# A change to a kernel

A Trainium2 kernel in raw Bass. Each change is traced through the code before it is run; then its result is given, and at the end why.

## The inputs

From the reference program:

~~~python
D_MODEL = 1024
BATCH = 1
SEQ = 512
DEPTH = 2
N_MIXERS = 2
SB_HEADS = 16
SB_HEAD_DIM = D_MODEL // SB_HEADS
Q_BLOCK = 128
HG_EXPAND = 128
HG_HEADS = D_MODEL // HG_EXPAND
HG_KEY_DIM = HG_EXPAND
HG_VAL_DIM = D_MODEL // HG_HEADS
HG_CHUNK = 64
D_FF = 4 * D_MODEL
N_SB = (DEPTH + N_MIXERS - 1) // N_MIXERS
N_HG = DEPTH // N_MIXERS
EPS = 1e-6
CHUNK = 64
CONV_K = 4
GLA_HEADS = 4
GLA_DK = 64
GLA_DV = 128
GLA_QK = GLA_HEADS * GLA_DK
GLA_WIDTH = GLA_HEADS * GLA_DV
GLA_GATE_RANK = 16
GLA_GATE_TEMP = 16.0
DIFF_HEADS = 4
DIFF_DH = 64
DIFF_DV = 2 * DIFF_DH
DIFF_QK = DIFF_HEADS * 2 * DIFF_DH
DIFF_WIDTH = DIFF_HEADS * DIFF_DV
MIX_WIDTH = GLA_WIDTH + DIFF_WIDTH
GLA_CONV_WIDTH = 2 * GLA_QK + GLA_WIDTH
SPLIT_SIZES = (GLA_QK, GLA_QK, GLA_WIDTH, GLA_GATE_RANK, GLA_WIDTH,
               DIFF_QK, DIFF_QK, DIFF_WIDTH, DIFF_WIDTH)
IN_WIDTH = 2 * GLA_QK + 2 * GLA_WIDTH + GLA_GATE_RANK + 2 * DIFF_QK + 2 * DIFF_WIDTH
_drawn_inputs = setup_inputs
def setup_inputs(seed=0):
    out = dict(first_inputs(seed))
    for name, value in second_inputs(seed + 1).items():
        if name != "x":
            out[name + "_2"] = value
    return out
def setup_inputs(seed=0):
    import zlib
    import numpy as np
    out = dict(_drawn_inputs(seed))
    spreads = {}
    factors = {'norm_gains': 2.988,
     'sb_q_gain': 8.0,
     'sb_k_gain': 8.0,
     'hg_norm_gain': 8.0,
     'b_ada_2': 3.701,
     'norm_g_2': 8.0,
     'w_gk_2': 3.286,
     'b_gk_2': 8.0,
     'gla_norm_g_2': 8.0,
     'qn_g_2': 8.0,
     'kn_g_2': 8.0,
     'lam_q1_2': 8.0,
     'lam_k1_2': 8.0,
     'lam_q2_2': 6.952,
     'lam_k2_2': 8.0,
     'diff_norm_g_2': 8.0}
    for name, (base, spread) in spreads.items():
        noise = np.random.default_rng([zlib.crc32(name.encode()), seed]).standard_normal(out[name].shape)
        drawn = base * np.exp(spread * noise) if base else spread * noise
        out[name] = __import__('jax').numpy.asarray(drawn.astype(out[name].dtype))
    for name, factor in factors.items():
        out[name] = (out[name] * factor).astype(out[name].dtype)
    return out
~~~

## The kernel

This version passes the check below. Parts that the changes do not touch are left out, as marked.

~~~python
import math
from contextlib import ExitStack
import numpy as np
import concourse.bass as bass
from concourse import mybir
P = 128
SEQ = 512
D_MODEL = 1024
KT = D_MODEL // P
ST = SEQ // P
D_FF = 4 * D_MODEL
FH = D_FF // 2 // P
# ... lines 13 to 16 left out
DH = 64
# ... lines 18 to 51 left out
M_ONES, M_HEADS, M_ID, M_KEEP = range(4)
N_MATS = M_KEEP + ST
LEVELS = [64, 32, 16, 8, 4, 2, 1]
NL = len(LEVELS) + 1
def vector_columns():
    at, n = {}, 0
    for name, width in [("ng00", KT), ("ng01", KT), ("ng10", KT), ("ng11", KT), ("qg", 1), ("kg", 1), ("hgg", 1),
                        ("c", KT)]:
        at[name] = n
        n += width
    for l in range(2):
        for name, width in [("norm_g", KT), ("b_ada", MOD_TILES), ("conv", 4 * KT), ("b_gk", 2), ("gla_g", 1),
                            ("qn", 1), ("kn", 1), ("diff_g", 1), ("lam", 4)]:
            at[f"{name}{l}"] = n
            n += width
    return at, n
VC, NVEC = vector_columns()
class At:
    def __init__(self, rep, j=None, body=0):
        if isinstance(j, int):
            rep, j = rep + j * body, None
        self.rep, self.j, self.body = rep, j, body
    def __add__(self, k):
        return At(self.rep + k, self.j, self.body)
    def of(self, mul, add=0):
        v = self.rep * mul + add
        return v if self.j is None else self.j * (self.body * mul) + v
# ... lines 79 to 81 left out
    def map(self, mul, add=0):
        return At(self.rep * mul + add, self.j, self.body * mul)
def build_program(nc, stream, ada_w, x_in, vecs_in, mats_in, lvmask_in, wgk_in, y_out):
    with ExitStack() as ctx:
        def sb(name, shape, dt):
            return ctx.enter_context(nc.sbuf_tensor(name, shape, dt))
        def psum(name, shape):
            return ctx.enter_context(nc.psum_tensor(name, shape, F32))
        def sem(name):
            return ctx.enter_context(nc.semaphore(name))
        x = sb("x", [P, KT, SEQ], F32)
        h_hi = sb("h_hi", [P, KT, SEQ], F32R)
        h_lo = sb("h_lo", [P, KT, SEQ], F32R)
        raw = sb("raw", [P, RAW, KT, P], F32)
        w_hi = sb("w_hi", [P, 2, KT, P], F32R)
        w_lo = sb("w_lo", [P, 2, KT, P], F32R)
        a_hi0 = sb("a_hi0", [P, KT, SEQ], F32R)
        a_lo0 = sb("a_lo0", [P, KT, SEQ], F32R)
        vecs = sb("vecs", [P, NVEC], F32)
        mats = sb("mats", [P, N_MATS, P], F32)
        lvmask = sb("lvmask", [P, NL, P], I32)
        mod = sb("mod", [P, 2, MOD_TILES], F32)
# ... lines 104 to 109 stand in the diff
            pass
        scr2 = sb("scr2", [P, 16, SEQ], F32)
        def a_hi(k):
            return a_hi0[:, k] if k < KT else a_hi1[:, k - KT]
        def a_lo(k):
            return a_lo0[:, k] if k < KT else a_lo1[:, k - KT]
        ps_g = [psum(f"ps_g{i}", [P, SEQ]) for i in range(2)]
        ps_zt = ctx.enter_context(nc.psum_tensor("ps_zt", [P, 4, SEQ], F32))
        ps_z, ps_t = [ps_zt[:, i] for i in range(3)], ps_zt[:, 3]
        ps_o = psum("ps_o", [P, SEQ])
        ps_s = psum("ps_s", [P, SEQ])
        vecs_in_sem, mats_in_sem, late_in = sem("vecs_in_sem"), sem("mats_in_sem"), sem("late_in")
        x_in_sem = [sem(f"x_in{k}") for k in range(KT)]
        raw_in = [sem(f"raw_in{i}") for i in range(RAW)]
        whi_ready = sem("whi_ready")
        wlo_ready = sem("wlo_ready")
        tile_used = sem("tile_used")
        x_ready = sem("x_ready")
        xsq_ready = sem("xsq_ready")
        acc_ready = sem("acc_ready")
        acc_zero = sem("acc_zero")
        nstat_ready = sem("nstat_ready")
        nln_done = sem("nln_done")
        nrstd_ready = sem("nrstd_ready")
        h_tmp = sem("h_tmp")
# ... lines 135 to 141 stand in the diff
        def ev(name):
            if name not in s:
                s[name] = sem(name)
            return s[name]
        def vec(name, k=0):
            return vecs[:, VC[name] + k:VC[name] + k + 1]
        def raw_slot(t):
            return t.rep % (RAW - 1) if t.rep < T_ATT_O else (t.rep - T_ATT_O) % RAW
        def raw_count(t):
            if t.rep < T_ATT_O:
                ring, before, n = RAW - 1, 0, t.rep
            else:
                ring, n = RAW, t.rep - T_ATT_O
                before = T_ATT_O // (RAW - 1) if raw_slot(t) < RAW - 1 else 0
            v = 16 * (before + n // ring + 1)
            return v if t.j is None else t.j * (16 * (t.body // ring)) + v
        def split_hi(act, t):
            act.wait_ge(raw_in[raw_slot(t)], raw_count(t))
            if t.rep >= 2:
                act.wait_ge(tile_used, t.of(1, -1))
            nc.scalar.activation(w_hi[:, t.rep % 2], raw[:, raw_slot(t)], ACT.Copy).then_inc(whi_ready, 1)
        def split_lo(pool, t):
            pool.wait_ge(whi_ready, t.of(1, 1))
            pool.wait_ge(wlo_ready, t.v)
            for i in range(0, KT, 2):
                ks = slice(i, i + 2)
                ins = nc.gpsimd.tensor_tensor(w_lo[:, t.rep % 2, ks], raw[:, raw_slot(t), ks],
                                              w_hi[:, t.rep % 2, ks].bitcast(F32), ALU.subtract)
            ins.then_inc(wlo_ready, 1)
        def split_lo_dve(dve, t):
            dve.wait_ge(whi_ready, t.of(1, 1))
            dve.wait_ge(wlo_ready, t.v)
            nc.vector.tensor_tensor(w_lo[:, t.rep % 2], raw[:, raw_slot(t)], w_hi[:, t.rep % 2].bitcast(F32),
                                    ALU.subtract).then_inc(wlo_ready, 1)
        def gemm(pe, t, o, rhs, kts, first, last, waits=None, free=None):
# ... lines 177 to 180 left out
            for n, (k, kk) in enumerate(kts):
                if waits is not None:
                    waits(pe, k, 0)
                nc.tensor.matmul(bank[:], w_hi[:, t.rep % 2, kk], rhs(k)[0], start=(first and n == 0), stop=False)
            for k, kk in kts:
                if waits is not None:
# ... lines 187 to 195 left out
            return h_hi[:, k], h_lo[:, k]
        def a_rhs(k):
            return a_hi(k), a_lo(k)
        ALL = [(k, k) for k in range(KT)]
        H1, H2 = ALL[:KT // 2], ALL[KT // 2:]
        def absolute(dst, src):
            return nc.vector.tensor_scalar(dst.bitcast(I32), src.bitcast(I32), 0x7FFFFFFF, None, ALU.bitwise_and)
        def early_hi(act, n, k, gain):
            act.activation(h_hi[:, k], x[:, k], ACT.Copy, scale=gain(k)).then_inc(hhi_ready, 1)
        def early_lo(dve, n, k, gain):
            dve.wait_ge(hhi_ready, KT * n + k + 1)
            nc.vector.scalar_tensor_tensor(h_lo[:, k], x[:, k], gain(k), h_hi[:, k].bitcast(F32), ALU.mult,
                                           ALU.subtract).then_inc(h_ready, 1)
        def rstd_act(act, n, power=-0.5):
            act.wait_ge(nstat_ready, n + 1)
            act.activation(rstd_x, ps_s[:], ACT.Ln, bias=small[:, 0:1], scale=1.0 / D_MODEL).then_inc(nln_done, 1)
            act.wait_ge(nln_done, n + 1)
            act.activation(rstd_x, rstd_x, ACT.Exp, scale=power).then_inc(nrstd_ready, 1)
        def clear_acc(dve, n):
            dve.wait_ge(nstat_ready, n + 1)
            nc.vector.memset(acc[:], 0.0).then_inc(acc_zero, 1)
            dve.wait_ge(acc_zero, n + 2)
        rstd_x = scr[:, 16]
# ... lines 219 to 224 stand in the diff
            nc.tensor.matmul(ps_s[:], mats[:, M_ONES], acc[:], start=True, stop=True).then_inc(nstat_ready, 1)
        def norm_act(act, n, shift):
            rstd_act(act, n)
            for k in range(KT):
                act.wait_ge(h_tmp, KT * (n - 4) + k + 1)
                act.activation(h_hi[:, k], tmp_x[k % 2], ACT.Identity, bias=shift(k)).then_inc(hhi_ready, 1)
        def norm_dve(dve, n, gain, shift, tiles_before):
            dve.wait_ge(nrstd_ready, n + 1)
            nc.vector.memset(acc[:], 0.0).then_inc(acc_zero, 1)
            dve.wait_ge(tile_used, tiles_before)
            for k in range(KT):
                if k >= 2:
                    lo_part(dve, n, k - 2, shift)
                dve.wait_ge(h_ready, KT * n + max(k - 1, 0))
                nc.vector.scalar_tensor_tensor(tmp_x[k % 2], x[:, k], gain(k), rstd_x, ALU.mult,
                                               ALU.mult).then_inc(h_tmp, 1)
            lo_part(dve, n, KT - 2, shift)
            lo_part(dve, n, KT - 1, shift)
            dve.wait_ge(acc_zero, n + 2)
        def lo_part(dve, n, k, shift):
            dve.wait_ge(hhi_ready, KT * n + k + 1)
            hi = h_hi[:, k].bitcast(F32)
            nc.vector.scalar_tensor_tensor(h_lo[:, k], tmp_x[k % 2], shift(k), hi, ALU.add,
                                           ALU.subtract).then_inc(h_ready, 1)
# ... lines 249 to 251 left out
        def resid_dve(dve, t, d, r, q, gate=None, squares=True, down=False, nxt=None):
# ... lines 253 to 259 left out
            elif gate is None:
# ... lines 261 to 271 left out
        def square_act(act, d, r, q, nxt=None):
# ... lines 273 to 277 left out
            act.activation(xsq[q.rep % 2], x[:, d.v], ACT.Square).then_inc(xsq_ready, 1)
        def prologue_act(act):
            c3 = small[:, 16:24]
            act.wait_ge(matr_ready, 3)
# ... lines 282 to 285 left out
            act.activation(c3, small[:, 24:32], ACT.Exp).then_inc(csil_act, 1)
        def blocks(ap, n):
            return ap.rearrange("p (b n) -> p b n", n=n)
        class Unit:
            def __init__(self, name, mat, width, sq, rstd):
                self.mat, self.width, self.sq, self.rstd = mat, width, sq, rstd
                self.sq_ready, self.stat_ready = sem(name + "_sq_ready"), sem(name + "_stat_ready")
                self.ln_done, self.rstd_ready = sem(name + "_ln_done"), sem(name + "_rstd_ready")
            def act_square(self, act, n, src):
                if n.rep:
                    act.wait_ge(self.stat_ready, n.v)
                act.activation(self.sq, src, ACT.Square).then_inc(self.sq_ready, 1)
            def pe_stat(self, pe, n):
                pe.wait_ge(self.sq_ready, n.of(1, 1))
                if n.rep:
                    pe.wait_ge(self.ln_done, n.v)
                nc.tensor.matmul(ps_s[:], mats[:, self.mat], self.sq, start=True,
                                 stop=True).then_inc(self.stat_ready, 1)
            def act_rstd(self, act, n, used, k):
                act.wait_ge(self.stat_ready, n.of(1, 1))
                if n.rep:
                    act.wait_ge(used, k)
                act.activation(self.rstd, ps_s[:], ACT.Ln, bias=small[:, 0:1],
# ... lines 309 to 314 stand in the diff
                self.src_ready, self.turned, self.done = (sem(name + "_src_ready"), sem(name + "_turned"),
                                                          sem(name + "_done"))
            def pe(self, pe, n, src, ready=None, free=None):
                pe.wait_ge(*(ready or (self.src_ready, n.of(1, 1))))
                if n.rep:
                    pe.wait_ge(self.done, n.v)
                if free:
                    pe.wait_ge(*free)
                for i in range(ST):
                    ins = nc.tensor.transpose(self.bank[:, i * P:(i + 1) * P], src[:, i * P:(i + 1) * P],
                                              mats[:, M_ID])
                ins.then_inc(self.turned, 1)
            def dve(self, dve, n, dst):
                dve.wait_ge(self.turned, n.of(1, 1))
                nc.vector.tensor_copy(dst, self.bank[:]).then_inc(self.done, 1)
        class LogSig:
            def __init__(self, name, buf):
                self.buf = buf
                self.abs_ready, self.exp_done = sem(name + "_abs_ready"), sem(name + "_exp_done")
                self.ln_ready, self.ready = sem(name + "_ln_ready"), sem(name + "_ready")
            def dve_abs(self, dve, n, src):
                if n.rep:
                    dve.wait_ge(self.ready, n.v)
                absolute(self.buf, src).then_inc(self.abs_ready, 1)
# ... lines 339 to 343 left out
            def dve_min(self, dve, n, src, dst):
                dve.wait_ge(self.ln_ready, n.of(1, 1))
                return nc.vector.scalar_tensor_tensor(dst, src, 0.0, self.buf, ALU.min,
                                                      ALU.subtract).then_inc(self.ready, 1)
# ... lines 348 to 354 left out
        att_unit = Unit("att", M_HEADS, DH, sq_b, rstd_b)
# ... lines 356 to 364 left out
        def att_z(pe, a, j):
# ... lines 366 to 371 left out
            for h in range(2):
                rows = slice(DH * h, DH * h + DH)
# ... lines 374 to 376 left out
        def att_wt(pe, a, j):
            pe.wait_ge(wexp_ready, unit(a, j, 1))
            for h in range(2):
                for i in range(j + 1):
                    ins = nc.tensor.transpose(z_bank[Z_SIDE[j]][:, h, P * i:P * i + P], e_b[j][:, h, P * i:P * i + P],
                                              mats[:, M_ID])
            ins.then_inc(wt_turned, 1)
        def att_pv(pe, b):
# ... lines 385 to 387 left out
            for i in range(ST):
                for h in range(2):
                    ins = nc.tensor.matmul(ps_o[DH * h:DH * h + DH, P * i:SEQ],
                                           vtok[b.rep % 2][:, P * i + DH * h:P * i + DH * h + DH],
# ... lines 392 to 394 left out
        def att_pe(pe, g, a, b):
# ... lines 396 to 411 left out
            if waits:
                norm_pe(pe, 0)
                nc.tensor.matmul(ps_t[:, 0:4], mats[:, M_ONES], sml[:, 52:56], start=True, stop=True
# ... lines 415 to 418 left out
            if g: att_unit.pe_stat(pe, g.map(2))
# ... lines 420 to 426 left out
            if g: att_unit.pe_stat(pe, g.map(2, 1))
# ... lines 428 to 455 left out
        def att_act(act, g, a, b):
# ... lines 457 to 467 left out
            if g:
# ... lines 469 to 473 left out
                att_unit.act_square(act, g.map(2), qn[g.rep % 2])
# ... lines 475 to 478 left out
            if g:
                act.wait_ge(au_ready, t.of(1, 2))
                att_unit.act_square(act, g.map(2, 1), kn[g.rep % 2])
# ... lines 482 to 490 left out
        def att_unit_dve(dve, a, j):
# ... lines 492 to 497 left out
            keep = mats[:, M_KEEP:M_KEEP + ST].rearrange("p i t -> p (i t)")[:, SEQ - w:SEQ]
# ... lines 499 to 502 left out
            nc.vector.tensor_tensor(e[:, :, 0:w], z, e[:, :, 0:w], ALU.subtract).then_inc(arg_ready, 1)
# ... lines 504 to 508 left out
        def att_olo_dve(dve, b):
            dve.wait_ge(ohi_ready, b.of(1, 1))
            nc.vector.tensor_tensor(a_lo0[:, b.v], ps_o[:], a_hi0[:, b.v].bitcast(F32),
                                    ALU.subtract).then_inc(olo_ready, 1)
# ... lines 513 to 587 left out
        ada_in = [sem(f"ada_in{i}") for i in range(ADA)]
# ... lines 589 to 610 left out
        def modulation_dve(dve, i):
            slot = i.rep % ADA
            dve.wait_ge(ada_in[slot], (i.rep // ADA + 1) * 16 if i.j is None else i.j * 16 + (i.rep // ADA * 16 + 16))
# ... lines 614 to 620 left out
        def modulation_pe(pe, i, col):
            pe.wait_ge(ada_part, i.of(1, 1))
            nc.tensor.matmul(ps_t[:, bass.ds(col.v, 1)], ada_sum[:, i.rep % ADA], mats[:, M_ONES, 0:1], start=True,
# ... lines 624 to 650 left out
        def ffn_act(act, m, T, n, R, Q, nxt=None):
            for half in range(2):
                for quarter in (2 * half, 2 * half + 1):
                    dst = a_hi0 if quarter % 2 == 0 else a_hi1
                    for j in quarter_loop(act, m, quarter):
                        for k in range(4):
# ... lines 657 to 671 left out
                            act.activation(dst[:, At(k, j, 4).v], r_b[k % 2], ACT.Square).then_inc(ahi_ready, 1)
# ... lines 673 to 695 left out
        def ffn_dve(dve, m, T, n, R, Q, nxt=None):
            dve.wait_ge(nrstd_ready, n + 1)
            clear_acc(dve, n)
            for half in range(2):
                for quarter in (2 * half, 2 * half + 1):
                    hi, lo = (a_hi0, a_lo0) if quarter % 2 == 0 else (a_hi1, a_lo1)
                    for j in quarter_loop(dve, m, quarter):
                        for k in range(4):
# ... lines 704 to 713 left out
                            nc.vector.tensor_tensor(lo[:, at], s_b[k % 2], hi[:, at].bitcast(F32),
                                                    ALU.subtract).then_inc(a_ready, 1)
# ... lines 716 to 735 left out
        h_ls, h_turn, h_unit = LogSig("h_ls", ls_b), Turn("h_v", ps_t), Unit("h_unit", M_ONES, P, hsq_b, hrstd_b)
# ... lines 737 to 745 left out
        ORDER_HG = [NL - 1] + list(range(NL - 1))
# ... lines 747 to 800 left out
        def hg_pe(pe, g, a, b):
# ... lines 802 to 814 left out
            if b: h_unit.pe_stat(pe, b)
# ... lines 816 to 868 left out
        def hg_act(act, g, a, b):
# ... lines 870 to 875 left out
            if b:
                act.wait_ge(hpv_ready, b.of(1, 1))
                act.wait_ge(holo_ready, b.v)
                h_unit.act_square(act, b, ps_o[:])
# ... lines 880 to 904 left out
        def hg_front_dve(dve, g, part, stage=0):
# ... lines 906 to 928 left out
            if part == 0:
# ... lines 930 to 934 left out
                nc.vector.tensor_tensor(kf_b, lf_b, bank, ALU.subtract).then_inc(hkf_ready, 1)
# ... lines 936 to 938 left out
                for i in range(ST):
                    ts = slice(P * i, P * i + P)
                    nc.vector.tensor_tensor_scan(bb[par][:, ts], mats[:, M_ONES], lf_b[:, ts], 0.0, ALU.mult,
# ... lines 942 to 944 left out
                nc.vector.tensor_tensor(cc[par], bb[par], kf_b, ALU.subtract).then_inc(hc_ready, 1)
# ... lines 946 to 979 left out
        def hg_sel_dve(dve, a, n):
# ... lines 981 to 986 left out
            dst, src, mask = blocks(sd_b, P), blocks(ps_z[n % 3][:], P), lvmask[:, ORDER_HG[n]]
            shape = [P, ST, P]
            if n:
                w = LEVELS[ORDER_HG[n]]
                dst, src = (v.rearrange("p i (b n) -> p i b n", n=2 * w)[:, :, :, w:2 * w] for v in (dst, src))
                mask, shape = blocks(mask, 2 * w)[:, :, w:2 * w], [P, ST, P // (2 * w), w]
            nc.vector.copy_predicated(dst, mask.unsqueeze(1).to_broadcast(shape), src).then_inc(hsel_done, 1)
        def hg_dve(dve, g, a, b):
# ... lines 995 to 1019 left out
            if b:
                dve.wait_ge(hohi_ready, b.of(1, 1))
                nc.vector.tensor_tensor(a_lo0[:, b.v], ot_b, a_hi0[:, b.v].bitcast(F32),
                                        ALU.subtract).then_inc(holo_ready, 1)
# ... lines 1024 to 1043 left out
        def hg_d_pool(pool, a, l):
# ... lines 1045 to 1047 left out
            if l == 7:
                n = SEQ // P - 1
                nc.gpsimd.tensor_tensor(blocks(d[:, 0:n * P], P), blocks(c[:, 0:n * P], P),
                                        b[:, P - 1:n * P:P].unsqueeze(2).to_broadcast([P, n, P]),
                                        ALU.subtract).then_inc(hdk_ready, 1)
# ... lines 1053 to 1056 left out
            nc.gpsimd.tensor_tensor(d[:, :, w:2 * w], b[:, :, w:2 * w], ref, ALU.subtract).then_inc(hd_ready, 1)
            nc.gpsimd.tensor_tensor(d[:, :, 0:w], c[:, :, 0:w], ref, ALU.subtract).then_inc(hdk_ready, 1)
# ... lines 1059 to 1061 left out
        ITEMS = [("gla", p) for p in range(GLA_PAIRS)] + [("diff", h) for h in range(DIFF_HEADS)]
        FIRST_TILE = {it: 1 + 6 * it[1] if it[0] == "gla" else 1 + 6 * GLA_PAIRS + 4 * it[1] for it in ITEMS}
        OWN = {"gla": {}, "diff": {1: [("evac", 0)], 2: [("stat", "q")], 3: [("evac", 1)], 4: [("stat", "k")],
                                   5: [("evac", 2)], 6: [("turn", "v")], 7: [("evac", 3)],
                                   8: [("ln", 3), ("evac2", 3), ("exp", 3)], 9: [("evac3", 3)]}}
        for _c in range(4):
            OWN["gla"].setdefault(2 * _c + 1, []).extend([("taps", _c), ("evac", _c)])
# ... lines 1069 to 1071 left out
        for _i in (1, 3, 5, 7, 9):
            OWN["gla"][_i].sort(key=lambda s: ("taps", "evac2", "evac").index(s[0]))
        for _c in range(4, 6):
            OWN["gla"].setdefault(2 * _c + 1, []).append(("evac", _c))
            OWN["gla"].setdefault(2 * _c + 2, []).extend([("ln", _c), ("evac2", _c), ("exp", _c)])
            OWN["gla"].setdefault(2 * _c + (3 if _c == 4 else 2), []).insert(0 if _c == 4 else 3, ("evac3", _c))
        BACK = {("gla", "gla"): {0: [("decay",)], 1: [("decay2",)], 2: [("turn", 0)], 4: [("turn", 1)],
                                 6: [("turn", "k")], 8: [("update",)], 10: [("read",), ("square", 0)],
                                 11: [("stat", 0), ("square", 1)], 12: [("olo", 0)], 13: [("stat", 1)],
                                 14: [("olo", 1)]},
                ("gla", "diff"): {0: [("decay",)], 1: [("decay2",), ("turn", 0)], 2: [("turn", 1)],
                                  3: [("turn", "k")], 4: [("update",)], 6: [("read",), ("square", 0)],
                                  7: [("stat", 0), ("square", 1)], 8: [("olo", 0)], 9: [("stat", 1)],
                                  10: [("olo", 1)]},
                ("diff", "diff"): {0: [("scores", 0)], 1: [("scores", 1)], 2: [("attn", 0), ("scores", 2)],
                                   4: [("attn", 1), ("scores", 3)], 5: [("attn", 2)], 7: [("attn", 3)],
                                   8: [("pv",), ("square", "o")], 9: [("stat", "o")], 10: [("olo", "o")]}}
        DRAIN = [[(0, 0, 3)], [(1, 0, 3)], [(0, 3, 5)], [(1, 3, 4)], [(1, 4, 5)], [(0, 5, 6)], [],
                 [], [(1, 5, 6), (0, 6, 7)], [(1, 6, 7)]]
        def schedule():
# ... lines 1092 to 1094 left out
            for it in ITEMS + [None]:
                n = 0 if it is None else (12 if it[0] == "gla" else 8)
# ... lines 1097 to 1103 left out
                if before:
                    back = BACK[before[0], it[0] if it else "diff"]
# ... lines 1106 to 1111 left out
                if it is None:
# ... lines 1113 to 1116 left out
                            steps += [("out",) + d for d in DRAIN[i]]
                before = it
            return steps
        STEPS = schedule()
        STATS = [s[1:] for s in STEPS if s[0] == "stat"]
        TURNS = [s[1:] for s in STEPS if s[0] == "turn"]
        SWISH = [s[1:] for s in STEPS if s[0] == "evac3"]
        SILUS = [s if s[0] == "gate" else s[1:] for s in STEPS if s[0] == "gate" or s[1:] in SWISH and s[0] == "evac"]
        def nth(order, key, l):
            return At(l * len(order) + order.index(key))
        def swish_n(c, it, l):
            return l * len(SWISH) + SWISH.index((c, it)) + 1
        def item_n(it, l, per=1):
            return (l * (GLA_PAIRS if it[0] == "gla" else DIFF_HEADS) + it[1]) * per
        def parity(it):
            return ITEMS.index(it) % 2
        res = [[scr[:, 6 * i + k] for k in range(6)] for i in range(2)]
        cv_b, bls_b, gx_b, glr_b = [scr[:, 12], scr[:, 13]], scr[:, 14], scr[:, 15], scr[:, 16]
        gb_b = [scr2[:, 0], scr2[:, 1]]
        bsq_b, brstd_b, bot_b, bvT_b = (scr2[:, 2 + i] for i in range(4))
        dec_b, ktok_b, vtok_b = scr2[:, 6], scr2[:, 7], [scr2[:, 8], scr2[:, 9]]
        st_b = scr2[:, 10:12].rearrange("p a s -> p (a s)")
# ... lines 1139 to 1145 stand in the diff
        glr_ready, gate_ready, gx_ready, gb_ready = ev("glr_ready"), ev("gate_ready"), ev("gx_ready"), ev("gb_ready")
        gdec_ready, gdec_exp, gdec_end, gk_ready = ev("gdec_ready"), ev("gdec_exp"), ev("gdec_end"), ev("gk_ready")
        gu_ready, gs_ready, go_ready = ev("gu_ready"), ev("gs_ready"), ev("go_ready")
        ds_ready, dmask_ready, dmax_ready, dneg_ready, dexp_ready = (ev("ds_ready"), ev("dmask_ready"),
                                                                     ev("dmax_ready"), ev("dneg_ready"), ev("dexp_ready"))
        drec_ready, dscale_ready, dp_ready, dattn_ready, dturned, dat_ready, dpv_ready = (
            ev("drec_ready"), ev("dscale_ready"), ev("dp_ready"), ev("dattn_ready"), ev("dturned"), ev("dat_ready"),
            ev("dpv_ready"))
        bog_ready, bohi_ready, bolo_ready = ev("bog_ready"), ev("bohi_ready"), ev("bolo_ready")
        N_BACK = 2 * GLA_PAIRS + DIFF_HEADS
        def out_n(it, m, l):
            return l * N_BACK + (2 * it[1] + m if it[0] == "gla" else 2 * GLA_PAIRS + it[1])
        def reader(tile, l):
            if tile == 0:
                return glr_ready, l + 1
            if tile < FIRST_TILE["diff", 0]:
                p, c = divmod(tile - 1, 6)
                if c < 4:
                    return cv_done, (l * GLA_PAIRS + p) * 12 + 3 * c + 3
                return bres_ready, swish_n(c, ("gla", p), l)
            h, c = divmod(tile - FIRST_TILE["diff", 0], 4)
            if c < 2:
                return bstd_used, nth(STATS, ("qk"[c], ("diff", h)), l).v + 1
            if c == 2:
                return dv_ready, item_n(("diff", h), l) + 1
            return bres_ready, swish_n(c, ("diff", h), l)
        def stat_src(name, it, l):
            t = T_B2 + l * B2_TILES + FIRST_TILE[it]
            if name in ("q", "k"):
                return ps_g[(t + "qk".index(name)) % 2], M_HEADS, DH
            return (ps_z[2] if name == 1 else ps_o), M_ONES, P
        def conv_tile(c, it):
            return {0: it[1], 1: 2 + it[1], 2: 4 + 2 * it[1], 3: 5 + 2 * it[1]}[c]
        def silu_src(c, it, l):
            return cv_b[c % 2] if it[0] == "gla" and c < 4 else ps_g[(T_B2 + l * B2_TILES + FIRST_TILE[it] + c) % 2][:]
        def b2_pe(pe, l):
            T = T_B2 + l * B2_TILES
            for s in STEPS:
                it = s[-1]
                if s[0] == "gemm":
                    tile, half = s[1], s[2]
                    gemm(pe, At(T + tile), T + tile, h_rhs, H2 if half else H1, not half, bool(half),
                         h_waits(4 + l) if tile == 0 else None,
                         reader(tile - 2, l) if tile >= 2 and not half else None)
                elif s[0] == "gate":
                    p = s[1]
                    pe.wait_ge(glr_ready, l + 1)
                    pe.wait_ge(late_in, 32)
                    nc.tensor.matmul(ps_z[p][:], wgk[:, l, P * p:P * p + P], glr_b[0:GATE_RANK], start=True,
                                     stop=True).then_inc(gate_ready, 1)
                elif s[0] == "out":
                    d, k0, k1 = s[1:]
                    tile = B2_TILES - KT + d
                    gemm(pe, At(T + tile), T + tile, a_rhs, ALL[k0:k1], k0 == 0, False,
# ... lines 1200 to 1210 stand in the diff
                    if s[1] == "k":
                        pe.wait_ge(gk_ready, item_n(it, l) + 1)
                    elif s[1] in (0, 1):
                        pe.wait_ge(bres_ready, swish_n(2 + s[1], it, l))
                    else:
                        pe.wait_ge(dv_ready, item_n(it, l) + 1)
                    if n.v:
                        pe.wait_ge(b_turn.done, n.v)
                    for i in range(ST):
                        ts = slice(P * i, P * i + P)
                        ins = nc.tensor.transpose(ps_t[:, ts], src[:, ts], mats[:, M_ID])
                    ins.then_inc(b_turn.turned, 1)
                elif s[0] == "update":
                    pe.wait_ge(b_turn.done, nth(TURNS, ("k", it), l).v + 1)
                    for c in range(NCH):
                        r = slice(CHUNK * (c % 2), CHUNK * (c % 2) + CHUNK)
                        for m in range(2):
                            ins = nc.tensor.matmul(
                                ps_z[c % 2][DH * m:DH * m + DH, P * (c // 2):P * (c // 2) + P],
                                ktok_b[r, P * (c // 2) + DH * m:P * (c // 2) + DH * m + DH],
                                vtok_b[m][r, P * (c // 2):P * (c // 2) + P], start=True, stop=True,
                                skip_group_check=True)
                    ins.then_inc(gu_ready, 1)
                elif s[0] == "read":
# ... lines 1235 to 1238 left out
                    for c in range(NCH):
                        cs = slice(CHUNK * c, CHUNK * c + CHUNK)
                        for m in range(2):
                            r = slice(DH * m, DH * m + DH)
# ... lines 1243 to 1246 left out
                elif s[0] == "scores":
                    j, w = s[1], P * (s[1] + 1)
                    pe.wait_ge(bstd_used, nth(STATS, ("k", it), l).v + 1)
                    pe.wait_ge(dexp_ready, (item_n(it, l) * ST + j) * 2)
                    for m in range(2):
                        r = slice(DH * m, DH * m + DH)
                        nc.tensor.matmul(ps_z[m][:, 0:w], res[parity(it)][0][r, P * j:P * j + P],
                                         res[parity(it)][1][r, 0:w], start=True, stop=True).then_inc(ds_ready, 1)
                elif s[0] == "attn":
# ... lines 1256 to 1258 left out
                    for i in range(j + 1):
                        ts = slice(P * i, P * i + P)
                        ins = nc.tensor.transpose(ps_z[2][:, ts], p_b[j % 2][0][:, ts], mats[:, M_ID])
# ... lines 1262 to 1269 left out
        def b2_act(act, l):
            T = T_B2 + l * B2_TILES
            for s in STEPS:
# ... lines 1273 to 1280 left out
                elif s[0] == "gate":
# ... lines 1282 to 1285 left out
                    b_ls.act(act, nth(SILUS, s, l))
# ... lines 1287 to 1293 left out
                elif s[0] == "ln":
                    b_ls.act(act, nth(SILUS, s[1:], l))
                elif s[0] == "exp":
                    act.wait_ge(b_ls.ready, nth(SILUS, s[1:], l).v + 1)
                    dst = res[parity(it)][s[1]]
                    act.activation(dst, dst, ACT.Exp).then_inc(bexp_ready, 1)
                elif s[0] == "evac" and it[0] == "diff" and s[1] < 3:
# ... lines 1301 to 1303 left out
                    if s[1] < 2:
                        b_unit.act_square(act, nth(STATS, ("qk"[s[1]], it), l), bank)
                    else:
                        n = nth(TURNS, ("v", it), l)
# ... lines 1308 to 1310 left out
                elif s[0] == "square":
                    n = nth(STATS, s[1:], l)
                    src, mat, width = stat_src(s[1], it, l)
                    if s[1] in (0, 1):
                        act.wait_ge(go_ready, item_n(it, l, 2) + s[1] + 1)
                        b_unit.act_square(act, n, src[:])
                    elif s[1] == "o":
                        act.wait_ge(dpv_ready, item_n(it, l) + 1)
                        b_unit.act_square(act, n, src[:])
                elif s[0] == "stat":
                    n = nth(STATS, s[1:], l)
                    b_unit.width = stat_src(s[1], it, l)[2]
                    b_unit.act_rstd(act, n, bstd_used, n.v)
# ... lines 1324 to 1344 left out
        def b2_silu_dve(dve, l, c, it, src):
            dve.wait_ge(bexp_ready, swish_n(c, it, l))
            dst = res[parity(it)][c]
            scale = float(DH) ** -0.5 if it[0] == "gla" and c == 0 else 1.0
            nc.vector.scalar_tensor_tensor(dst, dst, scale, src, ALU.mult, ALU.mult).then_inc(bres_ready, 1)
        def b2_dve(dve, l):
            T = T_B2 + l * B2_TILES
            for s in STEPS:
                it = s[-1]
                if s[0] == "gate":
                    p, n = s[1], nth(SILUS, s, l)
                    dve.wait_ge(gx_ready, l * 2 + p + 1)
                    b_ls.dve_abs(dve, n, gx_b)
                elif s[0] == "gate2":
                    p, n = s[1], nth(SILUS, ("gate", s[1]), l)
                    b_ls.dve_min(dve, n, gx_b, gx_b)
                    dve.wait_ge(b_ls.ready, n.v + 1)
                    for c in range(NCH):
                        cs = slice(CHUNK * c, CHUNK * c + CHUNK)
                        nc.vector.tensor_tensor_scan(gb_b[p][:, cs], mats[:, M_ONES, 0:CHUNK], gx_b[:, cs], 0.0,
                                                     ALU.mult, ALU.add).then_inc(gb_ready, 1)
                elif s[0] == "taps":
                    c, bank = s[1], ps_g[(T + FIRST_TILE[it] + s[1]) % 2]
                    src = silu_src(c, it, l)
                    dve.wait_ge(cv_first, (l * GLA_PAIRS + it[1]) * 4 + c + 1)
                    done = (l * GLA_PAIRS + it[1]) * 12 + 3 * c
                    for tap in range(1, 4):
                        if tap > 1:
                            dve.wait_ge(cv_done, done + tap - 1)
# ... lines 1374 to 1379 stand in the diff
                    if it[0] == "gla" and c < 4:
                        dve.wait_ge(cv_done, (l * GLA_PAIRS + it[1]) * 12 + 3 * c + 3)
                    b_ls.dve_abs(dve, nth(SILUS, (c, it), l), silu_src(c, it, l))
                elif s[0] == "evac2":
# ... lines 1384 to 1389 stand in the diff
                    dve.wait_ge(b_unit.rstd_ready, n + 1)
                    if s[1] in ("q", "k"):
                        gain = vec(f"qn{l}") if s[1] == "q" else small[:, 3 + l:4 + l]
                        nc.vector.scalar_tensor_tensor(res[parity(it)]["qk".index(s[1])], src[:], gain, brstd_b,
                                                       ALU.mult, ALU.mult).then_inc(bstd_used, 1)
                        continue
                    m = s[1] if it[0] == "gla" else 0
                    k = out_n(it, m, l)
                    gain = vec(f"gla_g{l}") if it[0] == "gla" else small[:, 5 + l:6 + l]
                    dve.wait_ge(bolo_ready, k)
                    nc.vector.scalar_tensor_tensor(bot_b, src[:], gain, brstd_b, ALU.mult,
                                                   ALU.mult).then_inc(bstd_used, 1)
                    dve.wait_ge(bstd_used, n + 1)
                    z = res[parity(it)][4 + m] if it[0] == "gla" else res[parity(it)][3]
                    nc.vector.tensor_tensor(bot_b, bot_b, z, ALU.mult).then_inc(bog_ready, 1)
                elif s[0] == "olo":
                    k = out_n(it, s[1] if it[0] == "gla" else 0, l)
                    dve.wait_ge(bohi_ready, k + 1)
                    nc.vector.tensor_tensor(a_lo0[:, k % N_BACK], bot_b, a_hi0[:, k % N_BACK].bitcast(F32),
                                            ALU.subtract).then_inc(bolo_ready, 1)
                elif s[0] == "turn":
                    dst = {"k": ktok_b, 0: vtok_b[0], 1: vtok_b[1], "v": res[parity(it)][2]}[s[1]]
                    b_turn.dve(dve, nth(TURNS, s[1:], l), dst)
# ... lines 1413 to 1462 left out
        def b2_pool(pool, l):
            T = T_B2 + l * B2_TILES
            for s in STEPS:
# ... lines 1466 to 1469 left out
                elif s[0] == "decay":
# ... lines 1471 to 1474 left out
                    nc.gpsimd.tensor_tensor(blocks(dec_b, CHUNK), g,
                                            g[:, :, CHUNK - 1:CHUNK].to_broadcast([P, NCH, CHUNK]),
                                            ALU.subtract).then_inc(gdec_ready, 1)
# ... lines 1478 to 1481 left out
        def _(sp):
# ... lines 1483 to 1488 left out
            sp.dma_start(mats[:], mats_in.rearrange("p (m f) -> p m f", f=P)).then_inc(mats_in_sem, 16)
# ... lines 1490 to 1523 left out
        def _(act):
# ... lines 1525 to 1527 left out
            for k in range(KT):
# ... lines 1529 to 1532 left out
                act.activation(xsq[k % 2], x[:, k], ACT.Square).then_inc(xsq_ready, 1)
# ... lines 1534 to 1540 left out
                split_hi(act, At(T_B2 + l * B2_TILES + 1))
                norm_act(act, 4 + l, lambda k: mod[:, l, k:k + 1])
                b2_act(act, l)
                out_act(act, T_B2 + l * B2_TILES + B2_TILES - KT, (6 + l) * KT, (5 + l) * KT, l == 0, l == 1)
        @block.vector
        def _(dve):
            nc.vector.memset(acc[:], 0.0).then_inc(acc_zero, 1)
            nc.vector.memset(small[:, 0:1], EPS).then_inc(matr_ready, 1)
            dve.wait_ge(vecs_in_sem, 16)
            nc.vector.tensor_scalar(small[:, 1:2], vec("kg"), float(DH) ** -0.5, None, ALU.mult).then_inc(matr_ready, 1)
            c = vecs[:, VC["c"]:VC["c"] + KT]
            absolute(small[:, 16:24], c).then_inc(matr_ready, 1)
            for l in range(2):
                lam0 = LAM_INIT[l]
                nc.vector.tensor_scalar(small[:, 3 + l:4 + l], vec(f"kn{l}"), float(DH) ** -0.5, None, ALU.mult)
                nc.vector.tensor_scalar(small[:, 5 + l:6 + l], vec(f"diff_g{l}"), 1.0 - lam0, None, ALU.mult)
                q, k = (vecs[:, VC[f"lam{l}"] + i:VC[f"lam{l}"] + 4:2] for i in range(2))
                nc.vector.tensor_tensor(sml[:, 52 + 2 * l:54 + 2 * l], q, k, ALU.mult).then_inc(matr_ready, 1)
            dve.wait_ge(csil_act, 2)
            nc.vector.scalar_tensor_tensor(small[:, 24:32], c, 0.0, small[:, 16:24], ALU.min,
                                           ALU.subtract).then_inc(csil_dve, 1)
            dve.wait_ge(acc_zero, 1)
            for k in range(KT):
                early_lo(dve, 0, k, GAIN[0])
# ... lines 1565 to 1570 stand in the diff
            for l in range(2):
                nc.vector.tensor_scalar(sml[:, 60:61], sml[:, 56 + 2 * l:57 + 2 * l], LAM_INIT[l], None,
                                        ALU.add).then_inc(lam_ready, 1)
                dve.wait_ge(lam_ready, 2 * l + 1)
                nc.vector.tensor_tensor(sml[:, 48 + l:49 + l], sml[:, 57 + 2 * l:58 + 2 * l], sml[:, 60:61],
                                        ALU.subtract).then_inc(lam_ready, 1)
                dve.wait_ge(lam_ready, 2 * l + 2)
            pipelined(dve, att_dve, PAIRS)
            out_dve(dve, T_ATT_O, 0, KT, nxt=(1, GAIN[1]))
            ffn_dve(dve, 0, T_MLP0, 1, KT, 2 * KT, (2, GAIN[2]))
            clear_acc(dve, 2)
            dve.wait_ge(late_in, 32)
            nc.vector.memset(scr2[:, 4:9], 0.0).then_inc(hzero, 1)
            dve.wait_ge(hzero, 1)
            pipelined(dve, hg_dve, HG_HEADS)
            out_dve(dve, T_HG_O, 3 * KT, 3 * KT, nxt=(3, GAIN[3]), low=True)
            ffn_dve(dve, 1, T_MLP1, 3, 4 * KT, 4 * KT)
            for l in range(2):
                norm_dve(dve, 4 + l, lambda k: mod[:, l, KT + k:KT + k + 1], lambda k: mod[:, l, k:k + 1],
                         T_B2 + l * B2_TILES)
                b2_dve(dve, l)
                out_dve(dve, T_B2 + l * B2_TILES + B2_TILES - KT, (6 + l) * KT, (5 + l) * KT,
                        lambda d: mod[:, l, bass.ds(d.of(1, 2 * KT), 1)], l == 0)
# ... lines 1594 to 1604 left out
def lay_out(np, a):
# ... lines 1606 to 1642 left out
    mats = np.stack([r == r + 0 * c, r // DH == c // DH, r == c] + keep,
# ... lines 1644 to 1648 left out
    parts = [stream, ada, a["x"][0].T.reshape(KT, P, SEQ), vecs, mats, lvmask, wgk]
# ... lines 1650 to 1665 left out
~~~

## The check

Each version is built for the chip and then run in the instruction-level simulator with its race detector on. The run must end, and the outputs must be finite and agree with the reference within bounds. A version can fail by a data race, a semaphore race, a deadlock, NaN or inf, wrong values, a read of memory that it has not written, or a refusal by the build. The simulator fills memory that was never written with NaN and refuses most reads of bytes that still belong to an earlier tile.

## Change 1, to the kernel above

~~~diff
--- before.py
+++ after.py
@@ -104,6 +104,7 @@
         small = sb("small", [P, 32], F32)
         sml = sb("sml", [P, 64], F32)
         acc = sb("acc", [P, SEQ], F32)
+        rmats = sb("rmats", [P, 2, P], F32R)
         wgk = sb("wgk", [GATE_RANK, 2, 2 * P], F32)
         scr = sb("scr", [P, 17, SEQ], F32)
         with nc.sbuf_tensor("a_hi1", [P, KT, SEQ], F32R) as a_hi1, nc.sbuf_tensor("a_lo1", [P, KT, SEQ], F32R) as a_lo1:
@@ -135,7 +136,7 @@
         scaled = sem("scaled")
         hhi_ready = sem("hhi_ready")
         h_ready = sem("h_ready")
-        matr_ready = sem("matr_ready")
+        matr_ready, rmats_ready = sem("matr_ready"), sem("rmats_ready")
         y_done = sem("y_done")
         csil_act, csil_dve, lam_dot, lam_ready = sem("csil_act"), sem("csil_dve"), sem("lam_dot"), sem("lam_ready")
         s = {}
@@ -219,6 +220,7 @@
         tmp_x = [scr[:, 14], scr[:, 15]]
         def norm_pe(pe, n):
             pe.wait_ge(mats_in_sem, 16)
+            pe.wait_ge(rmats_ready, 1)
             pe.wait_ge(acc_ready, KT * (n + 1))
             if n:
                 pe.wait_ge(nln_done, n)
@@ -309,6 +311,24 @@
                                scale=1.0 / self.width).then_inc(self.ln_done, 1)
                 act.wait_ge(self.ln_done, n.of(1, 1))
                 act.activation(self.rstd, self.rstd, ACT.Exp, scale=-0.5).then_inc(self.rstd_ready, 1)
+        class SplitUnit(Unit):
+            def __init__(self, name, mat, width, sq, rstd, hi, lo):
+                super().__init__(name, mat, width, sq, rstd)
+                self.hi, self.lo, self.lo_ready = hi, lo, sem(name + "_lo_ready")
+            def act_square(self, act, n, src):
+                super().act_square(act, n, src)
+                act.activation(self.hi, src, ACT.Square).then_inc(self.sq_ready, 1)
+            def dve_low(self, dve, n):
+                dve.wait_ge(self.sq_ready, n.of(2, 2))
+                nc.vector.tensor_tensor(self.lo, self.sq, self.hi.bitcast(F32), ALU.subtract).then_inc(self.lo_ready, 1)
+            def pe_stat(self, pe, n, mat=None):
+                ones = rmats[:, self.mat if mat is None else mat]
+                pe.wait_ge(self.sq_ready, n.of(2, 2))
+                if n.rep:
+                    pe.wait_ge(self.ln_done, n.v)
+                nc.tensor.matmul(ps_s[:], ones, self.hi, start=True, stop=False)
+                pe.wait_ge(self.lo_ready, n.of(1, 1))
+                nc.tensor.matmul(ps_s[:], ones, self.lo, start=False, stop=True).then_inc(self.stat_ready, 1)
         class Turn:
             def __init__(self, name, bank):
                 self.bank = bank
@@ -1139,7 +1159,8 @@
         at_b = scr2[:, 6:10]
         p_b = [[scr2[:, 10 + 2 * j + m] for m in range(2)] for j in range(2)]
         b_ls, b_turn = LogSig("b_ls", bls_b), Turn("b_turn", ps_t)
-        b_unit = Unit("b_unit", M_HEADS, DH, bsq_b, brstd_b)
+        b_unit = SplitUnit("b_unit", M_HEADS, DH, bsq_b, brstd_b, a_lo1[:, KT - 2],
+                           a_lo1[:, KT - 1])
         cv_first = ev("cv_first")
         bstd_used, bexp_ready, bres_ready, cv_done, dv_ready = (ev("bstd_used"), ev("bexp_ready"), ev("bres_ready"),
                                                                 ev("cv_done"), ev("dv_ready"))
@@ -1200,11 +1221,7 @@
                          lambda e, k, term: e.wait_ge(bolo_ready, l * N_BACK + k + 1), reader(tile - 2, l) if k0 == 0 else None)
                 elif s[0] == "stat":
                     n = nth(STATS, s[1:], l)
-                    pe.wait_ge(b_unit.sq_ready, n.v + 1)
-                    if n.v:
-                        pe.wait_ge(b_unit.ln_done, n.v)
-                    nc.tensor.matmul(ps_s[:], mats[:, stat_src(s[1], it, l)[1]], bsq_b, start=True,
-                                     stop=True).then_inc(b_unit.stat_ready, 1)
+                    b_unit.pe_stat(pe, n, stat_src(s[1], it, l)[1])
                 elif s[0] == "turn":
                     src = {"k": res[parity(it)][1], 0: res[parity(it)][2], 1: res[parity(it)][3], "v": bvT_b}[s[1]]
                     n = nth(TURNS, s[1:], l)
@@ -1374,6 +1391,8 @@
                         nc.vector.scalar_tensor_tensor(src[:, tap:SEQ], bank[:, 0:SEQ - tap],
                                                        vec(f"conv{l}", (3 - tap) * KT + conv_tile(c, it)),
                                                        src[:, tap:SEQ], ALU.mult, ALU.add).then_inc(cv_done, 1)
+                elif s[0] == "evac" and it[0] == "diff" and s[1] < 2:
+                    b_unit.dve_low(dve, nth(STATS, ("qk"[s[1]], it), l))
                 elif s[0] == "evac" and (it[0] == "gla" or s[1] == 3):
                     c = s[1]
                     dve.wait_ge(tile_used, T + FIRST_TILE[it] + c + 1)
@@ -1384,6 +1403,8 @@
                     b_ls.dve_min(dve, nth(SILUS, s[1:], l), silu_src(s[1], it, l), res[parity(it)][s[1]])
                 elif s[0] == "evac3":
                     b2_silu_dve(dve, l, s[1], it, silu_src(s[1], it, l))
+                elif s[0] == "square":
+                    b_unit.dve_low(dve, nth(STATS, s[1:], l))
                 elif s[0] == "stat":
                     n = nth(STATS, s[1:], l).v
                     src = stat_src(s[1], it, l)[0]
@@ -1565,6 +1586,7 @@
                 sum_dve(dve, At(k))
             dve.wait_ge(mats_in_sem, 16)
             clear_acc(dve, 0)
+            nc.vector.tensor_copy(rmats[:], mats[:, M_ONES:M_HEADS + 1]).then_inc(rmats_ready, 1)
             dve.wait_ge(csil_act, 3)
             nc.vector.tensor_tensor(csil, c, small[:, 16:24], ALU.mult).then_inc(csil_dve, 1)
             dve.wait_ge(csil_act, 4)
~~~

### Trace

1. The hunks, in order.
- Adds SBUF `rmats` `[P, 2, P]` F32R, 2·128·4 = 1024 bytes per partition.
- Adds semaphore `rmats_ready`.
- `norm_pe` gains `pe.wait_ge(rmats_ready, 1)` for every n.
- Adds class `SplitUnit`: buffers `hi`, `lo`, semaphore `lo_ready`, two squares per use, two matmuls into `ps_s`.
- `b_unit` becomes a `SplitUnit` with `hi = a_lo1[:, 6]`, `lo = a_lo1[:, 7]`.
- `b2_pe` "stat" calls `b_unit.pe_stat(pe, n, mat)`.
- `b2_dve` gains `dve_low` for diff "evac" 0 and 1.
- `b2_dve` gains `dve_low` for "square".
- The vector prologue gains `tensor_copy(rmats[:], mats[:, M_ONES:M_HEADS + 1])` with `rmats_ready` +1, after `clear_acc(dve, 0)`.

2. Space and shape of `rmats`. The growth is 1 KiB, and `RAW`, `ADA` and `MOD_TILES` are in left-out lines, so no total can be formed. `mats[:, M_ONES:M_HEADS + 1]` is `mats[:, 0:2]`, shape [128, 2, 128], equal to `rmats[:]`. Both sit in SBUF and VectorE may read and write there. The DMA of `mats` is covered by `dve.wait_ge(mats_in_sem, 16)`, two lines earlier. The copied values are 0 and 1 (`r == r + 0 * c`, `r // DH == c // DH`), which a rounded format keeps. Closed.

3. Who raises `rmats_ready`, and when? The only increment is on the vector queue:
`for k ...: sum_dve(dve, At(k))`
`dve.wait_ge(mats_in_sem, 16)`
`clear_acc(dve, 0)`
`nc.vector.tensor_copy(rmats[:], ...).then_inc(rmats_ready, 1)`.
`clear_acc` with n = 0 opens with `dve.wait_ge(nstat_ready, n + 1)`, that is `nstat_ready >= 1`. Then it clears `acc` and waits `acc_zero >= 2`. So the copy is issued only after `nstat_ready` has reached 1.

4. Who raises `nstat_ready`? The printed increment is the last line of `norm_pe`: `nc.tensor.matmul(ps_s[:], mats[:, M_ONES], acc[:], start=True, stop=True).then_inc(nstat_ready, 1)`. In `norm_pe(pe, 0)` it stands behind `mats_in_sem >= 16`, the new `rmats_ready >= 1`, and `acc_ready >= 8`. The first call is under `if waits: norm_pe(pe, 0)` in `att_pe`. Before the change the order was: eight `sum_dve` steps complete, the matmul fires, `nstat_ready` becomes 1, and DVE clears `acc`.

5. Can anything else release either wait? On PE, the wait for `rmats_ready` holds every later tensor instruction on that queue, since the sequencer takes instructions in order. On DVE, the wait for `nstat_ready` holds the copy for the same reason. With `rmats_ready` = 0 and `nstat_ready` = 0: PE needs the copy, and the copy needs PE's matmul. The other calls are `norm_pe` with n >= 1, and they also carry `rmats_ready >= 1`, so none could raise `nstat_ready` first. ScalarE only waits on it: `rstd_act` has `act.wait_ge(nstat_ready, n + 1)`. Some lines of `att_pe` are left out, but `nstat_ready` means "statistic n is in `ps_s`" to `rstd_act`, and a count of 1 before that matmul would break the passing version. The cycle does not depend on timing.

6. Does the cycle need the new wait for any data? `norm_pe`'s matmul reads `mats[:, M_ONES]`, not `rmats`, so the wait only adds the edge. That does not loosen it: a semaphore wait blocks whether or not its data is used.

7. `SplitUnit` counts. `super().act_square` raises `sq_ready` to 2n+1 and the second ACTIVATE to 2n+2. `n.of(2, 2)` is 2n+2 in both readers: 2 at n = 0, 8 at n = 3. A wait at the total of two in-order ScalarE increments is unambiguous. `lo_ready` is raised once per use and awaited as n+1. Are the source lines free for overwriting? For n > 0 the first square waits `stat_ready >= n`, raised by the second matmul of use n−1, after which `hi` and `lo` have both been read; `dve_low` follows `sq_ready`. Closed.

8. Every stat needs one `dve_low`. Stats q and k get theirs at diff "evac" 0 and 1; stats 0, 1 and "o" get theirs at "square". In `BACK[("gla", "gla")]`, slot 10 has "square" 0, slot 11 "stat" 0 then "square" 1, slot 13 "stat" 1. DVE therefore issues low 0, its stat work, then low 1, matching ScalarE's order. No cycle arises there.

9. Matmul operands. `ones`, `self.hi` and `self.lo` are all F32R of [128, 128] or [128, 512]; the output is 512 fp32, one 2 KiB bank. The Trainium skill's PSUM page says that a matmul with `first_mm` clears the bits of the whole bank, and that one without it adds where the bit is set; here `start=True` then `start=False` go to `ps_s` with nothing between them on PE, so the sum of high and low parts is right. The bit view of `hi` for the subtraction is a same-size `bitcast(F32)`. The split itself leaves finite values.

10. Aliasing of `hi` and `lo`. The `with` over `a_hi1` and `a_lo1` ends at `pass`, and `scr2`, [P, 16, SEQ], takes the freed 32 KiB. If the allocator reuses the same start, `a_lo1[:, 6]` and `[:, 7]` are `scr2[:, 14]` and `scr2[:, 15]`. Printed mixer buffers use `scr2` 0 to 13 (`p_b` ends at 10 + 2 + 1 = 13). The two slots do not meet these. Other users of slots 14 and 15 may sit in left-out lines. Whether `a_lo1`'s last readers are finished is covered by the earlier phases: `b2` runs after the second FFN's output, whose matmuls feed the residual and the norm statistics. Nothing printed conflicts.

11. Weighing. The mixer-side edits in steps 7 to 10 look consistent, and step 2 shows legal operands with small growth. Step 5 is different: `norm_pe(pe, 0)` waits for `rmats_ready`, which DVE raises only after `clear_acc(dve, 0)` has seen `nstat_ready >= 1`, which only that `norm_pe` raises. This is certain on every schedule and is met in the prologue, before any changed mixer code runs. The forecast is a stop in which PE and DVE wait on each other.

Verdict before the run: it deadlocks (chance of passing: 2 in 100).

### Result

The version deadlocked.

~~~text
DeadlockException: Deadlock detected!
simulate(): machine quiescent with 16 timeline(s) still parked — deadlock:
  core 0 I-11934: parked on SemWait { wait: SyncWait { sync_type: semaphore, id: 122, ant_name: Some("nstat_ready"), wait_mode: sem_ge_imm, wait_value: Some(1), wait_reg: None }, receive_overhead_ns: 7 }
  core 0 I-16201: parked on SemWait { wait: SyncWait { sync_type: semaphore, id: 115, ant_name: Some("whi_ready"), wait_mode: sem_ge_imm, wait_value: Some(3), wait_reg: None }, receive_overhead_ns: 8 }
  core 0 I-17597: parked on SemWait { wait: SyncWait { sync_type: semaphore, id: 116, ant_name: Some("wlo_ready"), wait_mode: sem_ge_reg, wait_value: None, wait_reg: Some("SP_tmp_77") }, receive_overhead_ns: 0 }
  core 0 I-218: parked on SemWait { wait: SyncWait { sync_type: semaphore, id: 130, ant_name: Some("rmats_ready"), wait_mode: sem_ge_imm, wait_value: Some(1), wait_reg: None }, receive_overhead_ns: 12 }
  core 0 I-8116: parked on SemWait { wait: SyncWait { sync_type: semaphore, id: 122, ant_name: Some("nstat_ready"), wait_mode: sem_ge_imm, wait_value: Some(1), wait_reg: None }, receive_overhead_ns: 8 }
[cut]
~~~

## Trying a fix

Step 5 already found this: `nstat_ready` (id 122) and `rmats_ready` (id 130) are each parked at wait value 1. The repair tried here raises `rmats_ready` without PE's matmul: the copy moves ahead of `clear_acc(dve, 0)`, still behind `mats_in_sem`. The message is cut.

~~~diff
--- before.py
+++ after.py
@@ -1586,6 +1586,6 @@
                 sum_dve(dve, At(k))
             dve.wait_ge(mats_in_sem, 16)
+            nc.vector.tensor_copy(rmats[:], mats[:, M_ONES:M_HEADS + 1]).then_inc(rmats_ready, 1)
             clear_acc(dve, 0)
-            nc.vector.tensor_copy(rmats[:], mats[:, M_ONES:M_HEADS + 1]).then_inc(rmats_ready, 1)
             dve.wait_ge(csil_act, 3)
             nc.vector.tensor_tensor(csil, c, small[:, 16:24], ALU.mult).then_inc(csil_dve, 1)
~~~

The copy now needs only the matrix DMA and the earlier DVE work that the first statistic already needed, so `norm_pe(pe, 0)` can run and release `clear_acc`. No count or size changes. The remaining risk is mixer code that the deadlock hid: likely other users of `scr2` slots 14 and 15, or a wait in left-out lines. The printed counts and orders of `SplitUnit` agree, so a pass is likely. Chance of passing: 85 in 100.

The patched version passed the check.

The run confirms that the moved copy releases `norm_pe(pe, 0)` and that the mixer edits behind it pass together; no run tested those hunks singly, and the patched version was not run on a chip. The patch cures the fault and keeps the whole change. It gives up only that `clear_acc(dve, 0)` now follows the copy on DVE. Another place is PE: the wait could move from `norm_pe` into `SplitUnit.pe_stat`, where `rmats` is read; no run tested that.

## Why change 1 failed

The deciding rule comes from the code: a wait holds its whole queue until the increment arrives, and here that increment lay behind a wait that the held queue had to satisfy. Before the change, `norm_pe(pe, 0)` waited only for the matrix DMA and for the `acc_ready` sums, both of which come ahead of `clear_acc(dve, 0)`. A chip would be harmed too: the hang page of the Trainium skill names an unsatisfiable set of semaphore waits as a usual cause of kernel hangs. The failing version was not run on a chip.

The trace in hindsight. Steps 3 to 5 decided it, and they hold. Steps 4 and 5 rested partly on left-out lines of `att_pe` and on the meaning of `nstat_ready`; the parked waits bear them out. Step 9 is wrong that nothing stands between the two matmuls on PE: the wait for `lo_ready` does, but no other matmul, so its conclusion is unharmed. Step 10 placed `scr2` over `a_hi1` and `a_lo1` by assuming how the allocator reuses space, and left unseen users of slots 14 and 15 open. The patched version keeps the `SplitUnit` edits, the `rmats` allocation and the buffers in `a_lo1`, so for this check it settles the doubts of steps 2 and 7 to 10 taken together; it settles nothing about a chip.

To carry over. When a new wait is put on a queue, follow the increment that must satisfy it back through every earlier wait on its own queue, helper calls such as `clear_acc` included, and check that none needs, directly or through another queue, an instruction that the new wait holds.
